# A change to a kernel

A Trainium2 kernel in raw Bass. Each change is traced through the code before it is run; then its result is given, and at the end why.

## The inputs

From the reference program:

~~~python
D_MODEL = 1024
BATCH = 1
SEQ = 256
DEPTH = 2
DN_HEADS = 8
DN_DK = 128
DN_DV = 128
DN_CONV = 4
DN_CHUNK = 64
SB_HEADS = 8
SB_DH = 64
SB_BLOCK = 128
D_FF = 3584
N_EXPERTS = 8
TOP_K = 2
MOE_BLOCK = 128
EPS = 1e-6
N_DENSE = (DEPTH + 1) // 2
N_MOE = DEPTH // 2
N_BRANCH = 2
DN_QK = DN_HEADS * DN_DK
DN_V = DN_HEADS * DN_DV
SB_W = SB_HEADS * SB_DH
_WIDTHS = (2 * DN_QK + DN_V, DN_V, DN_HEADS, DN_HEADS, SB_W, SB_W, SB_W, N_BRANCH * D_MODEL)
IN_COLS = sum(_WIDTHS)
SPLIT_AT = tuple(int(s) for s in np.cumsum(_WIDTHS)[:-1])
DEPTH_2 = 1
N_MEM = 256
SSD_D_INNER = D_MODEL
SSD_HEAD_DIM = 64
SSD_HEADS = SSD_D_INNER // SSD_HEAD_DIM
SSD_GROUPS = 4
SSD_HEADS_PER_GROUP = SSD_HEADS // SSD_GROUPS
SSD_STATE = 128
SSD_CONV = 4
SSD_CHUNK = 128
SSD_CONV_DIM = SSD_D_INNER + 2 * SSD_GROUPS * SSD_STATE
DIL_PAIRS = ((128, 1), (512, 4), (2048, 16))
DIL_HEADS_PER_GROUP = 4
DIL_HEAD_DIM = 64
DIL_HEADS = len(DIL_PAIRS) * DIL_HEADS_PER_GROUP
MEM_HEADS = 4
OFF_Z = 0
def setup_inputs(seed=0):
    out = dict(first_inputs(seed))
    for name, value in second_inputs(seed + 1).items():
        if name != "x":
            out[name + "_2"] = value
    return out
def setup_inputs(seed=0):
    import zlib
    import numpy as np
    out = dict(_drawn_inputs(seed))
    spreads = {}
    factors = {'dn_out_norm': 2.702,
     'router_b': 3.534,
     'dil_q_norm_w_2': 5.625,
     'dil_k_norm_w_2': 4.982,
     'mem_norm_w_2': 5.187,
     'mem_q_norm_w_2': 7.384,
     'mem_k_norm_w_2': 6.007,
     'ssd_conv_b_2': 8.0,
     'ssd_d_2': 8.0,
     'ssd_norm_w_2': 5.355,
     'norm_ffn_w_2': 3.814}
    for name, (base, spread) in spreads.items():
        noise = np.random.default_rng([zlib.crc32(name.encode()), seed]).standard_normal(out[name].shape)
        drawn = base * np.exp(spread * noise) if base else spread * noise
        out[name] = __import__('jax').numpy.asarray(drawn.astype(out[name].dtype))
    for name, factor in factors.items():
        out[name] = (out[name] * factor).astype(out[name].dtype)
    return out
~~~

## The kernel

This version passes the check below. Parts that the changes do not touch are left out, as marked.

~~~python
from contextlib import ExitStack
import numpy as np
import concourse.bass as bass
from concourse import mybir
F32 = mybir.dt.float32
U32 = mybir.dt.uint32
I32 = mybir.dt.int32
ALU = mybir.AluOpType
ACT = mybir.ActivationFunctionType
AX = mybir.AxisListType
P = 128
T = 256
TT = T // P
D = 1024
KC = D // P
EPS = 1e-6
NEG = -1.0e30
R = 3
SLOT = 4096
NSIG = 24
L = 2
# ... lines 22 to 43 left out
NK = 128
TOPK = 16
def constants():
# ... lines 47 to 49 left out
    cols = {
# ... lines 51 to 104 left out
class Kern:
    def __init__(self, nc, ctx, a):
        self.nc, self.ctx, self.a = nc, ctx, a
        self.banks = [[ctx.enter_context(nc.semaphore(f"stage{p}_signal{i}")) for i in range(NSIG)] for p in range(2)]
        self.stage_no = 0
        self.loaded = [ctx.enter_context(nc.semaphore(f"weights_loaded{s}")) for s in range(R)]
        self.used = ctx.enter_context(nc.semaphore("weights_used"))
# ... lines 112 to 114 left out
        self.ps = ctx.enter_context(nc.psum_tensor("psum_all", [P, 8, 512], F32))
        self.issued = 0
    def sb(self, name, shape, dt=F32, ctx=None):
        return (ctx or self.ctx).enter_context(self.nc.sbuf_tensor(name, shape, dt))
    def add_group(self, name, n, loads, each=1):
        g0 = len(self.value)
# ... lines 121 to 125 left out
    def load_value(self, g, it=0, each=1):
        return self.value[g] + it * (16 * each)
    def issue(self, sp, upto):
        upto = min(upto, len(self.value))
        for name, g0, n, loads, each in self.groups:
# ... lines 131 to 133 left out
            def one(q, it, g0=g0, loads=loads):
                g = g0 + q
                wait = it * R + (g - R + 1)
                if not isinstance(wait, int) or wait > 0:
                    sp.wait_ge(self.used, wait)
                for dst, src in loads(q, it, self.ring[:, g % R]):
                    sp.dma_start(dst, src).then_inc(self.loaded[g % R], 16)
# ... lines 141 to 155 left out
    def stage(self, name):
        return Stage(self, name)
class Stage:
    def __init__(self, k, name):
        self.k, self.name = k, name
    def __enter__(self):
        k = self.k
        self.ctx = ExitStack()
        self.sems = iter(k.banks[k.stage_no % 2])
        self.block = self.ctx.enter_context(k.nc.Block())
# ... lines 166 to 169 left out
    def signals(self, n):
        return [next(self.sems) for _ in range(n)]
    def clear_last(self, pool):
        for s in self.cleared:
            pool.sem_clear(s)
    def __exit__(self, *e):
        return self.ctx.__exit__(*e)
def over_rounds(eng, n, body):
# ... lines 178 to 183 left out
        for it in range(full):
# ... lines 185 to 190 left out
def linear(k, group, n, h, dest, blk0, each=1, ahead=R):
    g0 = k.start[group]
    with k.stage(group) as st:
        block = st.block
        psum_free, copied = st.signals(2)
        @block.gpsimd
        def _(pool):
            st.clear_last(pool)
        @block.sync
        def _(sp):
            k.issue(sp, g0 + n + ahead)
        @block.tensor
        def _(pe):
            def panel(q, it):
                s = (g0 + q) % R
                pe.wait_ge(k.loaded[s], k.load_value(g0 + q, it, each))
                pe.wait_ge(psum_free, it * R + (q + 1))
                w = k.ring[:, s].rearrange("p (c n) -> p c n", c=KC)
# ... lines 209 to 212 left out
                mm.then_inc(k.used, 1)
            over_rounds(pe, n, panel)
        @block.scalar
        def _(act):
            act.sem_inc(psum_free, R)
            def panel(q, it):
                s = (g0 + q) % R
                act.wait_ge(k.used, it * R + (g0 + q + 1))
                src = k.ps[:, 2 * s:2 * s + 2, :].rearrange("p b (j t) -> p (b j) t", j=2)
                act.activation(dest[:, bass.ds(it * (4 * R) + (blk0 + 4 * q), 4)], src, ACT.Copy).then_inc(psum_free, 1)
            over_rounds(act, n, panel)
# ... lines 224 to 227 left out
def place_rows(ps, rows, p0=0):
    return ps[p0:p0 + rows, :, :].rearrange("p b (j t) -> p (b j) t", j=2)
PARAMS = [
    (0, 0, 48, "ada_b0", "ada_b", 0), (0, 48, 8, "norm_mix0", "norm_mix", 0), (0, 56, 8, "norm_ffn0", "norm_ffn", 0),
    (0, 64, 1, "out_norm0", "dn_out_norm", 0), (0, 65, 8, "c", "c", 0), (0, 73, 8, "final_norm", "final_norm", None),
    (1, 0, 48, "ada_b1", "ada_b", 1), (1, 48, 8, "norm_mix1", "norm_mix", 1), (1, 56, 8, "norm_ffn1", "norm_ffn", 1),
# ... lines 234 to 240 left out
def prologue(k):
    a = k.a
    with ExitStack() as ctx:
# ... lines 244 to 246 left out
        with k.stage("prologue") as st:
            block = st.block
            in_tables, in_rows, in_x, rows_zero, turned, moved, exp_a = st.signals(7)
            n_rows = [0]
            @block.gpsimd
            def _(pool):
                pool.memset(rows[:], 0.0).then_inc(rows_zero, 1)
            @block.sync
            def _(sp):
                sp.dma_start(k.tables[:], a["table_main"]).then_inc(in_tables, 16)
                sp.dma_start(xrow[:], a["x"][0].rearrange("(i p) d -> p i d", p=P)).then_inc(in_x, 16)
                k.issue(sp, R)
# ... lines 259 to 262 left out
                for tile, r0, n, name, src, layer in PARAMS:
                    v = a[src] if layer is None else a[src][layer]
                    v = v.rearrange("j (b p) -> (j b) p", p=P) if len(v.shape) == 2 else v.rearrange("(b p) -> b p", p=P)
                    load(rows[r0:r0 + n, tile, :], v)
                    k.col_at[name] = (tile, r0)
# ... lines 268 to 270 left out
                for r, src in ((82, "mem_q_norm_w_2"), (85, "mem_k_norm_w_2")):
                    for i, (c0, w0, n) in enumerate(((0, 0, 128), (0, 128, 64), (64, 0, 64), (0, 64, 128))):
                        row = r + (0, 1, 1, 2)[i]
                        load(rows[row:row + 1, 4, c0:c0 + n], a[src][:, w0:w0 + n])
                load(skip[:], a["ssd_d_2"].to_broadcast([P, SSH]))
                k.col_at.update(dil_q=(4, 80), dil_k=(4, 81), mem_q=(4, 82), mem_k=(4, 85), ssd_d=(4, 88))
                for l in range(L):
# ... lines 278 to 282 left out
                load(k.wdt[:], a["w_in_2"][0].rearrange("(c p) n -> p c n", p=P)[:, :, DT0:DT0 + 16])
                load(k.wrt[:], a["router_w"][0].rearrange("(c p) n -> p c n", p=P))
                load(k.rb[:], a["router_b"])
                sp.wait_ge(in_rows, n_rows[0])
            @block.tensor
            def _(pe):
                pe.wait_ge(in_tables, 16)
                pe.wait_ge(in_x, 16)
                for c in range(KC):
                    for i in range(TT):
                        mm = pe.transpose(half(k.ps, c)[:, i * P:(i + 1) * P], xrow[:, i, c * P:(c + 1) * P], k.ident)
                mm.then_inc(turned, 1)
                pe.wait_ge(in_rows, n_rows[0])
                for i in range(NPT):
                    mm = pe.transpose(k.ps[:, 4 + i // 4, (i % 4) * P:(i % 4 + 1) * P], rows[:, i, :], k.ident)
                mm.then_inc(turned, 1)
            @block.scalar
            def _(act):
                act.wait_ge(turned, 1)
                act.activation(k.xT[:], place_rows(k.ps, P)[:, 0:KC], ACT.Copy).then_inc(moved, 1)
                act.wait_ge(turned, 2)
                act.activation(k.cols[:, 0:4], k.ps[:, 4, :].rearrange("p (i r) -> p i r", i=4), ACT.Copy).then_inc(moved, 1)
                act.activation(k.cols[:, 4:5], k.ps[:, 5:6, 0:P], ACT.Copy).then_inc(moved, 1)
                act.wait_ge(moved, 3)
                act.activation(k.c_act[:], k.col("c", 0, 8), ACT.Silu).then_inc(moved, 1)
                act.wait_ge(in_rows, n_rows[0])
                for e in range(2):
                    act.activation(k.cols[64 * e:64 * e + 64, 4, 88:96],
                                   skip[64 * e:64 * e + 64].rearrange("p (b e) -> p e b", e=2)[:, e], ACT.Copy).then_inc(moved, 1)
                for n, i in ((DNH, 0), (DNH, 2), (SSH, 4)):
                    act.activation(k.nega[0:n, i:i + 1], k.hp[0:n, i:i + 1], ACT.Exp).then_inc(exp_a, 1)
            @block.vector
            def _(dve):
                dve.wait_ge(exp_a, 3)
                for n, i in ((DNH, 0), (DNH, 2), (SSH, 4)):
                    ins = dve.tensor_scalar(k.nega[0:n, i:i + 1], k.nega[0:n, i:i + 1], -1.0, None, ALU.mult)
                ins.then_inc(moved, 1)
# ... lines 320 to 363 stand in the diff
        rs = k.sb(f"rs_{name}", [P, T], ctx=ctx)
        with k.stage(name) as st:
            block = st.block
            squared, summed, mean, root, chain, done = st.signals(6)
            @block.gpsimd
            def _(pool):
                st.clear_last(pool)
            @block.scalar
            def _(act):
                for c in range(0, KC, 2):
                    act.activation(sq[:, c:c + 2], src[:, c:c + 2], ACT.Square).then_inc(squared, 1)
                act.wait_ge(mean, 1)
                act.activation(rs[:], rs[:], ACT.Sqrt).then_inc(root, 1)
            @block.tensor
            def _(pe):
                for c in range(KC):
                    pe.wait_ge(squared, c // 2 + 1)
                    mm = pe.matmul(half(k.ps, 0), k.ones, sq[:, c], start=(c == 0), stop=(c == KC - 1))
                mm.then_inc(summed, 1)
            @block.vector
            def _(dve):
                link = Chain(dve, chain)
                dve.wait_ge(summed, 1)
                dve.tensor_scalar(rs[:], half(k.ps, 0), 1.0 / D, EPS, ALU.mult, ALU.add).then_inc(mean, 1)
                dve.wait_ge(root, 1)
                link(dve.reciprocal(rs[:], rs[:]))
                link(dve.tensor_tensor(out[:], src[:], row_bc(rs[:], KC), ALU.mult))
                for c in range(KC):
                    if shift is None:
                        dve.tensor_scalar(out[:, c], out[:, c], scale[:, c:c + 1], None, ALU.mult).then_inc(done, 1)
                    else:
                        dve.tensor_scalar(out[:, c], out[:, c], scale[:, c:c + 1], shift[:, c:c + 1],
                                          ALU.mult, ALU.add).then_inc(done, 1)
def head_gates(k, name, w, n, ia, cols_g, rows_g, cols_b=None, rows_b=None, whole=False, out_b=None, keep=None):
    with ExitStack() as ctx:
        z = k.sb(f"z_{name}", [SSH, T], ctx=ctx)
        sp_ = k.sb(f"softplus_{name}", [SSH, T], ctx=ctx)
# ... lines 401 to 403 left out
        with k.stage(name) as st:
            block = st.block
            projected, biased, act_chain, logged, dve_chain, sums, turned, turned_out, spread, moved, has_beta = st.signals(11)
# ... lines 407 to 411 left out
            def _(pool):
                st.clear_last(pool)
            @block.tensor
            def _(pe):
# ... lines 416 to 422 left out
                for m, (tile, _, _) in enumerate(made):
                    for i in range(TT):
                        mm = pe.transpose(k.ps[:, 2, (2 * m + i) * n:(2 * m + i + 1) * n], tile[0:n, i * P:(i + 1) * P], k.ident[0:n, 0:n])
# ... lines 426 to 428 left out
                for m, (tile, _) in enumerate(rowed):
                    for hh in range(0, n, 4):
                        if done >= 2:
                            pe.wait_ge(moved, done - 1)
                        for e in range(4):
                            mm = pe.matmul(half(k.ps, 8 + 4 * (done % 2) + e), k.ident[0:n, hh + e:hh + e + 1].to_broadcast([n, P]),
# ... lines 435 to 438 left out
            def _(dve):
# ... lines 440 to 442 left out
                dve.tensor_scalar(z[0:n], half(k.ps, 0)[0:n], k.hp[0:n, ia + 1:ia + 2], None, ALU.add).then_inc(biased, 1)
                dve.wait_ge(logged, 1)
                link(dve.scalar_tensor_tensor(sp_[0:n], z[0:n], 0.0, sp_[0:n], ALU.max, ALU.add))
                link(dve.tensor_scalar(z[0:n], sp_[0:n], k.nega[0:n, ia:ia + 1], None, ALU.mult))
                if whole:
                    dve.tensor_tensor_scan(g[0:n], one[0:n], z[0:n], 0.0, ALU.mult, ALU.add).then_inc(sums, 1)
                else:
                    for i in range(TT):
                        ts = slice(i * P, (i + 1) * P)
                        ins = dve.tensor_tensor_scan(g[0:n, ts], one[0:n, ts], z[0:n, ts], 0.0, ALU.mult, ALU.add)
                    ins.then_inc(sums, 1)
                dve.wait_ge(turned, 1)
                for m, (_, cols, _) in enumerate(made):
                    dve.tensor_copy(cols[:], k.ps[:, 2, 2 * m * n:(2 * m + 2) * n].rearrange("p (i h) -> p i h", i=TT)).then_inc(turned_out, 1)
            @block.scalar
            def _(act):
# ... lines 459 to 467 left out
                for m, (_, rows) in enumerate(rowed):
                    for hh in range(0, n, 4):
                        act.wait_ge(spread, done + 1)
                        act.activation(rows[:, hh:hh + 4], place_rows(k.ps, P)[:, 8 + 4 * (done % 2):12 + 4 * (done % 2)], ACT.Copy).then_inc(moved, 1)
                        done += 1
def conv_silu(k, name, blk0, n, conv, bias=None):
    with ExitStack() as ctx:
        tmp = k.sb(f"tmp_{name}", [P, 2, T], ctx=ctx)
        with k.stage(name) as st:
            block = st.block
            tmp_free, step, tmp_ready = st.signals(3)
            tile, r0 = k.col_at[conv]
            @block.gpsimd
            def _(pool):
                st.clear_last(pool)
            @block.vector
            def _(dve):
                with dve.Fori(0, n // 2) as it:
                    for q in range(2):
                        x = k.proj[:, bass.ds(it * 2 + (blk0 + q), 1)]
                        y = tmp[:, q:q + 1]
                        def tap(j, q=q, it=it):
                            return k.cols[:, tile, bass.ds(it * 2 + (r0 + j * n + q), 1)]
                        dve.wait_ge(tmp_free, it * 2 + (q + 1))
                        dve.tensor_scalar(y, x, tap(3), None, ALU.mult).then_inc(step, 1)
                        for s in range(1, 4):
                            dve.wait_ge(step, it * 6 + (3 * q + s))
                            dve.scalar_tensor_tensor(y[:, :, s:T], x[:, :, 0:T - s], tap(3 - s), y[:, :, s:T],
                                                     ALU.mult, ALU.add).then_inc(step if s < 3 else tmp_ready, 1)
            @block.scalar
            def _(act):
                act.sem_inc(tmp_free, 2)
                with act.Fori(0, n // 2) as it:
                    for q in range(2):
                        act.wait_ge(tmp_ready, it * 2 + (q + 1))
                        b = 0.0 if bias is None else k.cols[:, k.col_at[bias][0], bass.ds(it * 2 + (k.col_at[bias][1] + q), 1)]
                        act.activation(k.proj[:, bass.ds(it * 2 + (blk0 + q), 1)], tmp[:, q:q + 1], ACT.Silu, bias=b).then_inc(tmp_free, 1)
def unit_rows(k, name, specs, ones):
    with ExitStack() as ctx:
        sq = k.sb(f"sq_{name}", [P, 8, T], ctx=ctx)
        with k.stage(name) as st:
            block = st.block
            squared, summed, mean, root, chain, done = st.signals(6)
            @block.gpsimd
            def _(pool):
                st.clear_last(pool)
            @block.scalar
            def _(act):
                for i, (b0, n, factor, eps, w) in enumerate(specs):
                    if i:
                        act.wait_ge(done, i)
                    act.activation(sq[:, 0:n], k.proj[:, b0:b0 + n], ACT.Square).then_inc(squared, 1)
                    act.wait_ge(mean, i + 1)
                    act.activation(sq[:, 0:n], sq[:, 0:n], ACT.Sqrt).then_inc(root, 1)
            @block.tensor
            def _(pe):
                for i, (b0, n, factor, eps, w) in enumerate(specs):
                    pe.wait_ge(squared, i + 1)
                    for c in range(0, n, 2):
                        mm = pe.matmul(k.ps[:, c // 2, :], ones, sq[:, c:c + 2], start=True, stop=True)
                    mm.then_inc(summed, 1)
            @block.vector
            def _(dve):
                link = Chain(dve, chain)
                for i, (b0, n, factor, eps, w) in enumerate(specs):
                    dve.wait_ge(summed, i + 1)
                    dve.tensor_scalar(sq[:, 0:n], place_rows(k.ps, P)[:, 0:n], factor, eps, ALU.mult, ALU.add).then_inc(mean, 1)
# ... lines 535 to 541 left out
def delta_rule(k, l):
    H = DNH
    SYS = [(c, hh) for c in range(TT) for hh in (0, 4)]
    with ExitStack() as ctx:
# ... lines 546 to 561 left out
        with k.stage(f"delta_products{l}") as st:
# ... lines 563 to 565 left out
            def _(pool):
                st.clear_last(pool)
            @block.sync
            def _(sp):
                sp.dma_start(level[:], k.a["table_level"].rearrange("p (n t) -> p n t", n=7)).then_inc(in_level, 16)
                sp.wait_ge(in_level, 16)
# ... lines 572 to 587 left out
            def _(dve):
# ... lines 589 to 592 left out
                for g, (c, hh) in enumerate(SYS):
                    for e in range(4):
                        dve.scalar_tensor_tensor(decay[:, g, e], grow[:, hh + e, c * P:(c + 1) * P], gcol[:, c, hh + e:hh + e + 1],
                                                 k.neg_le, ALU.subtract, ALU.add).then_inc(spread, 1)
# ... lines 597 to 615 left out
            def _(act):
                act.wait_ge(facs, 1)
                for c in range(2):
                    act.activation(fac[:, c], fac[:, c], ACT.Exp).then_inc(facs_e, 1)
                for g in range(4):
                    act.wait_ge(spread, 4 * g + 4)
                    act.activation(decay[:, g], decay[:, g], ACT.Exp).then_inc(decayed, 1)
                act.activation(grow[:, :, P:T], grow[:, :, P:T], ACT.Exp).then_inc(ends, 1)
        mt = k.proj[:, V0:V0 + 8].rearrange("p b (j t) -> p (b j) t", j=2).rearrange("p (g e) t -> p g e t", g=4)
        px = k.proj[:, K0:K0 + 8].rearrange("p b (j t) -> p (b j) t", j=2).rearrange("p (g e) t -> p g e t", g=4)
        with k.stage(f"delta_inverse{l}") as st:
# ... lines 627 to 631 left out
            def _(pool):
                st.clear_last(pool)
            @block.vector
            def _(dve):
                for g in range(4):
                    for x in (xi, xt):
                        dve.tensor_copy(x[:, g], row_bc(k.ident, 4)).then_inc(started, 1)
# ... lines 639 to 685 left out
            def _(act):
                for n in range(28):
                    act.wait_ge(right, n + 1)
                    if n >= 4:
                        act.wait_ge(both, n - 4 + 1)
                    act.activation(px[:, n % 4], bank(n % 2), ACT.Copy).then_inc(copied, 1)
# ... lines 692 to 694 left out
        with k.stage(f"delta_outputs{l}") as st:
# ... lines 696 to 700 left out
            def _(pool):
                st.clear_last(pool)
# ... lines 703 to 725 left out
            def _(act):
                act.wait_ge(first, 1)
                act.activation(v0[:, 0], banks(0), ACT.Copy).then_inc(first_out, 1)
                act.wait_ge(first, 2)
                act.activation(nw, banks(2), ACT.Copy, scale=-1.0).then_inc(first_out, 1)
                act.wait_ge(second, 1)
                act.activation(s1, banks(4), ACT.Copy).then_inc(second_out, 1)
                act.wait_ge(third, 1)
                act.activation(v0[:, 1], banks(0), ACT.Copy).then_inc(third_out, 1)
                act.wait_ge(second, 2)
                act.activation(o4[:, :, :, 0:P], banks(6), ACT.Copy).then_inc(second_out, 1)
                act.wait_ge(fourth, 1)
                act.activation(o4[:, :, :, P:T], banks(2), ACT.Copy).then_inc(third_out, 1)
    with ExitStack() as ctx:
        sq = k.sb(f"sq_out{l}", [P, 8, T], ctx=ctx)
        with k.stage(f"delta_norm{l}") as st:
# ... lines 742 to 745 left out
            def _(pool):
                st.clear_last(pool)
            @block.scalar
            def _(act):
                act.activation(sq[:], k.o[:, 0:8], ACT.Square).then_inc(squared, 1)
                act.activation(z, z, ACT.Silu).then_inc(squared, 1)
                act.wait_ge(mean, 1)
                act.activation(sq[:], sq[:], ACT.Sqrt).then_inc(root, 1)
            @block.tensor
            def _(pe):
                pe.wait_ge(squared, 1)
                for c in range(4):
                    mm = pe.matmul(k.ps[:, c, :], k.ones, sq[:, 2 * c:2 * c + 2], start=True, stop=True)
                mm.then_inc(summed, 1)
            @block.vector
            def _(dve):
                link = Chain(dve, chain)
                dve.wait_ge(summed, 1)
                dve.tensor_scalar(sq[:], place_rows(k.ps, P)[:, 0:8], 1.0 / P, EPS, ALU.mult, ALU.add).then_inc(mean, 1)
# ... lines 765 to 770 left out
def to_tokens(k, name, blk0, n, out):
    with k.stage(name) as st:
        turned, moved = st.signals(2)
        block = st.block
        @block.gpsimd
        def _(pool):
            st.clear_last(pool)
        @block.tensor
        def _(pe):
            for b in range(n):
                for i in range(TT):
                    mm = pe.transpose(place_rows(k.ps, P)[:, b, i * P:(i + 1) * P], k.proj[:, blk0 + b, i * P:(i + 1) * P], k.ident)
                mm.then_inc(turned, 1)
        @block.scalar
        def _(act):
            act.wait_ge(turned, n)
            for i in range(TT):
                act.activation(out[:, i].rearrange("p (b d) -> p b d", b=n), place_rows(k.ps, P)[:, 0:n, i * P:(i + 1) * P], ACT.Copy).then_inc(moved, 1)
def stick_breaking(k, l):
    W = T + P
    with ExitStack() as ctx:
# ... lines 792 to 796 left out
        with k.stage(f"sb_heads{l}") as st:
            block = st.block
            scored, z_ready, act_chain, logged, dve_chain, summed_in, summed, shifted, attn, out_ready, out_taken = st.signals(11)
            H = SBH
# ... lines 801 to 803 left out
            def _(pool):
                st.clear_last(pool)
            @block.tensor
            def _(pe):
# ... lines 808 to 822 left out
                def mix(h):
# ... lines 824 to 826 left out
                    r0 = 64 * (h % 2)
# ... lines 828 to 838 left out
            def _(dve):
# ... lines 840 to 848 left out
                def third(h):
# ... lines 850 to 852 left out
                    dve.tensor_tensor(diag(zz), diag(zz), row_bc(k.neg_lt, 2), ALU.add).then_inc(shifted, 1)
# ... lines 854 to 861 left out
            def _(act):
# ... lines 863 to 876 left out
                def take(b):
                    act.wait_ge(out_ready, 2 * b + 2)
                    act.activation(k.o[:, 8 + b], k.ps[:, 4 + b % 2, 0:T], ACT.Copy).then_inc(out_taken, 1)
# ... lines 880 to 886 left out
def branches(k, name, parts, gates, wout, gate):
    n_all = sum(len(p) for p, _ in parts) + 2
    first = parts[0][0][0][0]
    with ExitStack() as ctx:
        merged = k.sb(f"merged_{name}", [P, KC, T], ctx=ctx)
        tmp = k.sb(f"tmp_{name}", [P, KC, T], ctx=ctx)
        with k.stage(name) as st:
# ... lines 894 to 896 left out
            def _(pool):
                st.clear_last(pool)
            @block.sync
            def _(sp):
                k.issue(sp, first + n_all + R)
# ... lines 902 to 904 left out
            def _(act):
                for i in range(len(parts)):
                    act.activation(gate_of(i), gate_of(i), ACT.Sigmoid).then_inc(opened, 1)
# ... lines 908 to 910 left out
            def _(pe):
                for i, (panels, src0) in enumerate(parts):
# ... lines 913 to 915 left out
                    if wide:
                        total = sum(p[1] for p in panels)
                        if total > 4 or len(panels) > 1:
                            for g, kb in panels:
                                pe.wait_ge(k.loaded[g % R], k.value[g])
                        else:
                            pe.wait_ge(k.loaded[panels[0][0] % R], k.value[panels[0][0]])
# ... lines 923 to 930 left out
                        mm.then_inc(k.used, len(panels))
                    else:
                        for m, (g, _) in enumerate(panels):
                            pe.wait_ge(k.loaded[g % R], k.value[g])
# ... lines 935 to 939 left out
                            mm.then_inc(k.used, 1)
                pe.wait_ge(taken, len(parts))
                for m in range(2):
                    g = wout + m
                    pe.wait_ge(k.loaded[g % R], k.value[g])
# ... lines 945 to 949 left out
                    mm.then_inc(k.used, 1)
            @block.vector
            def _(dve):
                link = Chain(dve, chain)
                n_used = first
                for i, (panels, _) in enumerate(parts):
                    n_used += len(panels)
                    dve.wait_ge(k.used, n_used)
# ... lines 958 to 961 left out
                    else:
                        dve.wait_ge(taken, i)
                        link(dve.tensor_tensor(tmp[:], ps, gate_of(i), ALU.mult))
                        dve.tensor_tensor(merged[:], merged[:], tmp[:], ALU.add).then_inc(taken, 1)
                for j in range(KC):
                    dve.wait_ge(k.used, n_used + 1 + j // 4)
# ... lines 968 to 972 left out
def swiglu(k, group, experts, gate, weight=None):
    g0 = k.start[group]
    F = FF // 512
    with ExitStack() as ctx:
# ... lines 977 to 979 left out
        with k.stage(group) as st:
# ... lines 981 to 984 left out
            def _(pool):
                st.clear_last(pool)
                pool.memset(zero[:], 0.0).then_inc(zeroed, 1)
# ... lines 988 to 996 left out
            def _(sp):
# ... lines 998 to 1003 left out
                def rnd(e, f):
                    for q in range(R):
                        slot = k.ring[:, (g0 + q) % R]
                        sp.wait_ge(k.used, (e * F + f) * R + (g0 + q - R + 1))
# ... lines 1008 to 1013 left out
                        sp.dma_start(dst, src).then_inc(k.loaded[(g0 + q) % R], 16)
# ... lines 1015 to 1022 left out
            def _(pe):
# ... lines 1024 to 1026 left out
                def rnd(e, f):
                    it = e * F + f
                    for q in range(2):
                        pe.wait_ge(k.loaded[(g0 + q) % R], k.load_value(g0 + q, it))
# ... lines 1031 to 1037 left out
                    pe.wait_ge(k.loaded[(g0 + 2) % R], k.load_value(g0 + 2, it))
                    w2 = k.ring[:, (g0 + 2) % R].rearrange("p (b n) -> p b n", b=4)
                    for j in range(4):
# ... lines 1041 to 1044 left out
                        if j == 0:
                            mm.then_inc(k.used, 2)
                        if j == 3:
                            mm.then_inc(k.used, 1)
# ... lines 1049 to 1062 left out
            def _(dve):
                def rnd(e, f):
                    it = e * F + f
                    for j in range(4):
                        dve.wait_ge(silued, it * 4 + (j + 1))
                        dve.wait_ge(k.used, it * R + g0)
                        if weight is None:
                            dve.tensor_tensor(act_t[:, j:j + 1], s[:, j:j + 1], half(k.ps, 2 * j + 1).unsqueeze(1), ALU.mult).then_inc(hidden, 1)
                        else:
                            dve.tensor_tensor(s[:, j:j + 1], s[:, j:j + 1], half(k.ps, 2 * j + 1).unsqueeze(1), ALU.mult).then_inc(weighed, 1)
                            dve.wait_ge(weighed, it * 4 + (j + 1))
                            dve.tensor_tensor(act_t[:, j:j + 1], s[:, j:j + 1], weight[:, bass.ds(e, 1)], ALU.mult).then_inc(hidden, 1)
                over(dve, rnd)
                dve.wait_ge(out_done, 1)
                for j in range(KC):
                    dve.scalar_tensor_tensor(k.xT[:, j], acc[j], gate[:, j:j + 1], k.xT[:, j], ALU.mult, ALU.add).then_inc(chain, 1)
def router(k, weight):
    with ExitStack() as ctx:
# ... lines 1081 to 1088 left out
        with k.stage("router") as st:
# ... lines 1090 to 1092 left out
            def _(pool):
                st.clear_last(pool)
# ... lines 1095 to 1111 left out
            def _(dve):
# ... lines 1113 to 1127 left out
                dve.tensor_tensor(wt[:], wt[:], w2[:], ALU.add).then_inc(weighed, 1)
            @block.scalar
            def _(act):
                act.wait_ge(apart, 1)
                act.activation(pr[:, :, 1], pr[:, :, 1], ACT.Exp).then_inc(exped, 1)
                act.wait_ge(turned, 1)
                act.activation(wr[:], k.ps[0:NE, 2, 0:T], ACT.Copy).then_inc(turned_out, 1)
                act.wait_ge(spread, 1)
                act.activation(weight[:], place_rows(k.ps, P)[:, 8:16], ACT.Copy).then_inc(moved, 1)
def memory_keys(k, mk, mv):
    with ExitStack() as ctx:
        mt = k.sb("memT", [P, KC, T], ctx=ctx)
        with ExitStack() as c2:
            rows = k.sb("mem_rows", [P, TT, D], ctx=c2)
            with k.stage("memory_load") as st:
# ... lines 1143 to 1145 left out
                def _(pool):
                    st.clear_last(pool)
                @block.sync
                def _(sp):
                    sp.dma_start(rows[:], k.a["mem_2"][0].rearrange("(i p) d -> p i d", p=P)).then_inc(in_mem, 16)
                @block.tensor
                def _(pe):
                    pe.wait_ge(in_mem, 16)
                    for c in range(KC):
                        for i in range(TT):
                            mm = pe.transpose(half(k.ps, c)[:, i * P:(i + 1) * P], rows[:, i, c * P:(c + 1) * P], k.ident)
                    mm.then_inc(turned, 1)
                @block.scalar
                def _(act):
                    act.wait_ge(turned, 1)
                    act.activation(mt[:], place_rows(k.ps, P)[:, 0:KC], ACT.Copy).then_inc(moved, 1)
# ... lines 1162 to 1167 left out
        with k.stage("memory_k_move") as st:
            moved, = st.signals(1)
            @st.block.gpsimd
            def _(pool):
                st.clear_last(pool)
            @st.block.scalar
            def _(act):
                act.activation(mk[:], k.proj[:, 0:6], ACT.Copy).then_inc(moved, 1)
# ... lines 1176 to 1180 left out
        def _(pool):
            st.clear_last(pool)
        @st.block.sync
        def _(sp):
            sp.dma_start(dst, k.a[name]).then_inc(in_table, 16)
            sp.wait_ge(in_table, 16)
def memory_unit(k, name, b0, w, masks):
    with ExitStack() as ctx:
        sq = k.sb(f"sq_{name}", [P, 6, T], ctx=ctx)
        with k.stage(name) as st:
# ... lines 1191 to 1193 left out
            def _(pool):
                st.clear_last(pool)
            @block.scalar
            def _(act):
                act.activation(sq[:], k.proj[:, b0:b0 + 6], ACT.Square).then_inc(squared, 1)
                act.wait_ge(mean, 1)
                act.activation(sq[:], sq[:], ACT.Sqrt).then_inc(root, 1)
# ... lines 1201 to 1210 left out
            def _(dve):
                link = Chain(dve, chain)
                dve.wait_ge(summed, 1)
                dve.tensor_scalar(sq[:], place_rows(k.ps, P)[:, 0:6], 1.0 / MD, EPS, ALU.mult, ALU.add).then_inc(mean, 1)
# ... lines 1215 to 1219 left out
def ssd(k):
    W = T + P
    with ExitStack() as ctx:
# ... lines 1223 to 1229 left out
        with k.stage("ssd_products") as st:
# ... lines 1231 to 1233 left out
            def _(pool):
                st.clear_last(pool)
# ... lines 1236 to 1246 left out
            def _(dve):
                dve.wait_ge(turned, 1)
                for i in range(TT):
                    src = place_rows(k.ps, P)[:, 0:8, i * P:(i + 1) * P].rearrange("p b (h e) -> p b h e", h=2)
                    dt = dtcol[:, i].rearrange("p (b h) -> p b h", b=8).unsqueeze(3).to_broadcast([P, 8, 2, 64])
                    dve.tensor_tensor(xdt[:, i].rearrange("p (b h e) -> p b h e", b=8, h=2), src, dt, ALU.mult).then_inc(moved, 1)
            @block.scalar
            def _(act):
                act.wait_ge(multiplied, 1)
                act.activation(cb[:], k.ps[:, 4:8, 0:W], ACT.Copy).then_inc(moved, 1)
        dec = k.sb("ssd_decay", [P, 4, W], ctx=ctx)
        with k.stage("ssd_heads") as st:
            block = st.block
            spread, placed, exped, chain, weights, out_ready, out_taken = st.signals(7)
            H = SSH
            @block.gpsimd
            def _(pool):
                st.clear_last(pool)
            @block.tensor
            def _(pe):
                def row(h):
                    if h >= 2:
                        pe.wait_ge(placed, 3 * (h - 1))
                    pe.matmul(k.ps[:, h % 2, 0:T], k.ident[0:SSH, h:h + 1].to_broadcast([SSH, P]), g[:], start=True, stop=True).then_inc(spread, 1)
                def mix(h):
# ... lines 1272 to 1274 left out
                    r0 = 64 * (h % 2)
# ... lines 1276 to 1284 left out
            def _(dve):
                def place(h):
# ... lines 1287 to 1291 left out
                    dve.scalar_tensor_tensor(d[:, 0:P], r[:, 0:P], a0, k.neg_le, ALU.subtract, ALU.add).then_inc(placed, 1)
                    dve.tensor_scalar(d[:, P:T], r[:, P:T], a0, None, ALU.subtract).then_inc(placed, 1)
                    dve.scalar_tensor_tensor(d[:, T:W], r[:, P:T], a1, k.neg_le, ALU.subtract, ALU.add).then_inc(placed, 1)
# ... lines 1295 to 1297 left out
                def take(b):
                    dve.wait_ge(out_ready, 2 * b + 2)
                    dve.scalar_tensor_tensor(k.o[:, b], k.proj[:, XS0 + b], k.col("ssd_d", b, 1), k.ps[:, 4 + b % 2, 0:T],
                                             ALU.mult, ALU.add).then_inc(out_taken, 1)
# ... lines 1302 to 1309 left out
            def _(act):
                for h in range(H):
                    act.wait_ge(placed, 3 * h + 3)
                    act.activation(dec[:, h % 4], dec[:, h % 4], ACT.Exp).then_inc(exped, 1)
    with ExitStack() as ctx:
        sq = k.sb("ssd_sq", [P, 8, T], ctx=ctx)
        rs = k.sb("ssd_rs", [P, 4, T], ctx=ctx)
        with k.stage("ssd_norm") as st:
# ... lines 1318 to 1321 left out
            def _(pool):
                st.clear_last(pool)
            @block.scalar
            def _(act):
                act.activation(z, z, ACT.Silu).then_inc(squared, 1)
                act.wait_ge(gated, 1)
                act.activation(sq[:], k.o[:, 0:8], ACT.Square).then_inc(squared, 1)
                act.wait_ge(mean, 1)
                act.activation(rs[:], rs[:], ACT.Sqrt).then_inc(root, 1)
            @block.tensor
            def _(pe):
                pe.wait_ge(squared, 2)
                for q in range(SSG):
                    for e in range(2):
                        mm = pe.matmul(half(k.ps, q), k.ones, sq[:, 2 * q + e], start=(e == 0), stop=(e == 1))
                mm.then_inc(summed, 1)
            @block.vector
            def _(dve):
# ... lines 1340 to 1344 left out
                dve.tensor_scalar(rs[:], place_rows(k.ps, P)[:, 0:4], 1.0 / (2 * P), EPS, ALU.mult, ALU.add).then_inc(mean, 1)
# ... lines 1346 to 1369 left out
            def _(pool):
                st.clear_last(pool)
            @block.sync
            def _(sp):
                sp.dma_start(posi[:], k.a["positions_2"]).then_inc(in_pos, 16)
            @block.tensor
            def _(pe):
                for c in range(6):
                    pe.matmul(k.ps[:, c, :], k.perm, k.proj[:, DQ0 + 2 * c:DQ0 + 2 * c + 2], start=True, stop=True).then_inc(rotated, 1)
                pe.wait_ge(pos_f, 1)
                pe.matmul(k.ps[:, 7, 0:T], k.ones[0:1, :], posf[:], start=True, stop=True).then_inc(spread, 1)
# ... lines 1381 to 1405 left out
            def _(act):
                act.wait_ge(angled, 1)
                act.activation(sn[:], sn[:], ACT.Sin).then_inc(sined, 1)
                act.activation(cs[:], cs[:], ACT.Sin).then_inc(sined, 1)
def softmax_heads(k, name, n_items, width, score, scale, mask, mix, n_out, dst0):
    WM = max(width(n) for n in range(n_items))
    with ExitStack() as ctx:
        sc = k.sb(f"scores_{name}", [P, 2, WM], ctx=ctx)
# ... lines 1414 to 1421 left out
            def _(pool):
                st.clear_last(pool)
# ... lines 1424 to 1490 left out
def dilated(k):
# ... lines 1492 to 1494 left out
    with ExitStack() as ctx:
# ... lines 1496 to 1510 left out
        def mix(pe, n, pt):
            j, i = n // 2, n % 2
            r0 = 64 * (j % 2)
# ... lines 1514 to 1548 left out
def peer_choice(k, i1t, i2t, gt):
    H = PH
    with ExitStack() as ctx:
        qt = k.sb("peer_q", [P, 2 * H, T], ctx=ctx)
        linear(k, "peer_query", 4, k.h, qt, 0, ahead=2)
        sc = k.sb("peer_scores", [P, TT, 2 * H, NK], ctx=ctx)
# ... lines 1555 to 1561 left out
                def _(pool):
                    st.clear_last(pool)
                @block.sync
                def _(sp):
                    sp.dma_start(kn[:], k.a["peer_sub_keys_2"][0].rearrange("h c k d -> k (h c) d")).then_inc(in_keys, 16)
# ... lines 1567 to 1580 left out
                def _(act):
                    act.wait_ge(turned, 1)
                    act.activation(kt[:], four(0), ACT.Copy).then_inc(moved, 1)
                    for i in range(TT):
                        act.wait_ge(scored, i + 1)
                        act.activation(sc[:, i], four(4 * (1 - i)), ACT.Copy).then_inc(scores_out, 1)
# ... lines 1587 to 1601 left out
            def _(pool):
                st.clear_last(pool)
# ... lines 1604 to 1641 left out
            def _(act):
                act.wait_ge(apart, 1)
                act.activation(top[:], top[:], ACT.Exp).then_inc(exped, 1)
                act.wait_ge(turned, 1)
                for n, out in enumerate((i1t, i2t, gt)):
                    act.activation(out[:], half(k.ps, n), ACT.Copy).then_inc(moved, 1)
            @block.tensor
            def _(pe):
                pe.wait_ge(chosen, 4)
                for n, src in enumerate((key[:, 0], key[:, 1], top[:])):
                    for i in range(TT):
                        mm = pe.transpose(half(k.ps, n)[:, i * P:(i + 1) * P], src[:, i].rearrange("p h r -> p (h r)"), k.ident)
                mm.then_inc(turned, 1)
# ... lines 1655 to 1663 left out
            def _(pool):
                st.clear_last(pool)
# ... lines 1666 to 1686 left out
            def _(act):
                act.sem_inc(moved, 2)
                with act.Fori(0, T // Q) as it:
                    for b in range(2):
                        act.wait_ge(multiplied, it * 2 + b + 3)
                        act.activation(grid[:, :, bass.ds(it * Q + 4 * b, 4)], k.ps[:, b, :].rearrange("p (q j) -> p j q", q=4), ACT.Copy).then_inc(moved, 1)
def peer_experts(k, grid, dt):
    g0 = k.start["peer"]
# ... lines 1695 to 1704 left out
            def _(pool):
                st.clear_last(pool)
                pool.memset(zrow[:], 0.0).then_inc(zeroed, 1)
                pool.memset(zero, 0.0).then_inc(zeroed, 1)
            @block.sync
            def _(sp):
                k.issue(sp, g0 + NP + R)
# ... lines 1712 to 1805 left out
            def _(pool):
                st.clear_last(pool)
            @block.tensor
            def _(pe):
                for i in range(TT):
                    for c in range(KC):
                        mm = pe.transpose(k.ps[:, 2 * i + c // 4, (c % 4) * P:(c % 4 + 1) * P], k.xT[:, c, i * P:(i + 1) * P], k.ident)
                    mm.then_inc(turned, 1)
            @block.scalar
            def _(act):
                for i in range(TT):
                    act.wait_ge(turned, i + 1)
                    act.activation(rows[:, i].rearrange("p (b n) -> p b n", b=2), k.ps[:, 2 * i:2 * i + 2, :], ACT.Copy).then_inc(moved, 1)
            @block.sync
            def _(sp):
                for i in range(TT):
                    sp.wait_ge(moved, i + 1)
                    sp.dma_start(out[0, i * P:(i + 1) * P, :], rows[:, i, :]).then_inc(stored, 16)
                sp.wait_ge(stored, 16 * TT)
def setup(k):
    a = k.a
    k.ring = k.sb("weight_ring", [P, R, SLOT])
    k.xT = k.sb("residual", [P, KC, T])[:]
    k.h = k.sb("hidden_in", [P, KC, T])[:]
    k.cols = k.sb("param_cols", [P, NPT, P])
    k.col_at = {}
    k.mod = k.sb("mod", [P, L, 48])
    k.c_act = k.sb("c_act", [P, KC])
# ... lines 1834 to 1844 left out
    k.ident, k.ones, k.tri_ge, k.ones64 = table("ident"), table("ones"), table("tri_ge"), table("ones64")
    k.neg_le, k.msk_lt, k.neg_lt = table("neg_le"), table("msk_lt"), table("neg_lt")
    k.iota, k.perm, k.inv = table("iota"), table("perm"), table("inv")
    def col(name, i, n):
        tile, r0 = k.col_at[name]
        return k.cols[:, tile, r0 + i:r0 + i + n]
    k.col = col
# ... lines 1852 to 1946 left out
        turned = k.sb("down_turned", [P, KC, P], ctx=ctx)
# ... lines 1948 to 1962 left out
    main, _, level, memh, dil = constants()
    given = {n: np.ascontiguousarray(inputs[n]) for n in _INS}
    given.update(table_main=main, table_level=level, table_memh=memh, table_dil=dil)
# ... lines 1966 to 1973 left out
~~~

## The check

Each version is built for the chip and then run in the instruction-level simulator with its race detector on. The run must end, and the outputs must be finite and agree with the reference within bounds. A version can fail by a data race, a semaphore race, a deadlock, NaN or inf, wrong values, a read of memory that it has not written, or a refusal by the build. The simulator fills memory that was never written with NaN and refuses most reads of bytes that still belong to an earlier tile.

## Change 1, to the kernel above

~~~diff
--- before.py
+++ after.py
@@ -320,44 +320,56 @@
 def modulation(k):
     g0 = k.start["ada0"]
     n = 12
-    with k.stage("modulation") as st:
-        block = st.block
-        psum_free, added, scaled = st.signals(3)
-        @block.gpsimd
-        def _(pool):
-            st.clear_last(pool)
-        @block.sync
-        def _(sp):
-            k.issue(sp, g0 + 2 * n + R)
-        @block.tensor
-        def _(pe):
-            for l in range(L):
-                def panel(q, it, g=g0 + l * n, l=l):
-                    s = (g + q) % R
-                    pe.wait_ge(k.loaded[s], k.load_value(g + q, it))
-                    pe.wait_ge(psum_free, it * R + (l * n + q + 1))
-                    w = k.ring[:, s].rearrange("p (c n) -> p c n", c=KC)
-                    for j in range(4):
+    with ExitStack() as ctx:
+        row = k.sb("mod_row", [1, R, 512], ctx=ctx)
+        with k.stage("modulation") as st:
+            block = st.block
+            row_moved, turned, added, scaled = st.signals(4)
+            @block.gpsimd
+            def _(pool):
+                st.clear_last(pool)
+            @block.sync
+            def _(sp):
+                k.issue(sp, g0 + 2 * n + R)
+            @block.tensor
+            def _(pe):
+                for l in range(L):
+                    def panel(q, it, g=g0 + l * n, l=l):
+                        s = (g + q) % R
+                        pe.wait_ge(k.loaded[s], k.load_value(g + q, it))
+                        pe.wait_ge(row_moved, it * R + (l * n + q + 1))
+                        w = k.ring[:, s].rearrange("p (c n) -> p c n", c=KC)
                         for c in range(KC):
-                            mm = pe.matmul(k.ps[:, s, j:j + 1], w[:, c, j * P:(j + 1) * P], k.c_act[:, c:c + 1],
-                                           start=(c == 0), stop=(c == KC - 1))
-                    mm.then_inc(k.used, 1)
-                over_rounds(pe, n, panel)
-        @block.vector
-        def _(dve):
-            dve.sem_inc(psum_free, R)
-            for l in range(L):
-                def panel(q, it, g=g0 + l * n, l=l):
-                    dve.wait_ge(k.used, it * R + (g + q + 1))
-                    tile, r0 = k.col_at[f"ada_b{l}"]
-                    dve.tensor_tensor(k.mod[:, l, bass.ds(it * (4 * R) + 4 * q, 4)], k.ps[:, (g + q) % R, 0:4],
-                                      k.cols[:, tile, bass.ds(it * (4 * R) + (r0 + 4 * q), 4)], ALU.add).then_inc(psum_free, 1)
-                over_rounds(dve, n, panel)
-            dve.wait_ge(psum_free, 2 * n + R)
-            for l in range(L):
-                for j, w in ((1, "norm_mix"), (4, "norm_ffn")):
-                    sc = k.mod[:, l, 8 * j:8 * j + 8]
-                    dve.scalar_tensor_tensor(sc, sc, 1.0, k.col(f"{w}{l}", 0, 8), ALU.add, ALU.mult).then_inc(scaled, 1)
+                            mm = pe.matmul(k.ps[0:1, s], k.c_act[:, c:c + 1], w[:, c], start=(c == 0), stop=(c == KC - 1))
+                        mm.then_inc(k.used, 1)
+                        pe.wait_ge(row_moved, it * R + (l * n + q + 4))
+                        for j in range(4):
+                            mm = pe.transpose(k.ps[:, 3 + s, j:j + 1], row[0:1, s, j * P:(j + 1) * P], k.ident[0:1, 0:1])
+                        mm.then_inc(turned, 1)
+                    over_rounds(pe, n, panel)
+            @block.scalar
+            def _(act):
+                act.sem_inc(row_moved, R)
+                for l in range(L):
+                    def panel(q, it, g=g0 + l * n, l=l):
+                        s = (g + q) % R
+                        act.wait_ge(k.used, it * R + (g + q + 1))
+                        act.activation(row[0:1, s], k.ps[0:1, s], ACT.Copy).then_inc(row_moved, 1)
+                    over_rounds(act, n, panel)
+            @block.vector
+            def _(dve):
+                for l in range(L):
+                    def panel(q, it, g=g0 + l * n, l=l):
+                        dve.wait_ge(turned, it * R + (l * n + q + 1))
+                        tile, r0 = k.col_at[f"ada_b{l}"]
+                        dve.tensor_tensor(k.mod[:, l, bass.ds(it * (4 * R) + 4 * q, 4)], k.ps[:, 3 + (g + q) % R, 0:4],
+                                          k.cols[:, tile, bass.ds(it * (4 * R) + (r0 + 4 * q), 4)], ALU.add).then_inc(added, 1)
+                    over_rounds(dve, n, panel)
+                dve.wait_ge(added, 2 * n)
+                for l in range(L):
+                    for j, w in ((1, "norm_mix"), (4, "norm_ffn")):
+                        sc = k.mod[:, l, 8 * j:8 * j + 8]
+                        dve.scalar_tensor_tensor(sc, sc, 1.0, k.col(f"{w}{l}", 0, 8), ALU.add, ALU.mult).then_inc(scaled, 1)
 def rms(k, name, src, out, scale, shift=None, upto=0):
     with ExitStack() as ctx:
         sq = k.sb(f"sq_{name}", [P, KC, T], ctx=ctx)
~~~

### Trace

1. The diff, in order.
 - A tile `row` `[1, R, 512]` F32 is allocated around the stage, 6 KiB on a partition.
 - The signals become `row_moved, turned, added, scaled`; `psum_free` goes.
 - PE: the matmul output changes from four `[128,1]` columns of bank `s` to a `[1,512]` row of bank `s`. `k.used` is still incremented once a panel. Then come a second wait and four transposes into bank `3 + s`, columns 0 to 3, with `turned` +1.
 - ScalarE: new, copies the bank `s` row to `row[0:1, s]`, `row_moved` +1, seeded with R = 3.
 - VectorE: reads bank `3 + s` after `turned`, writes `k.mod`, `added` +1. The final wait is `added >= 2 * n`.

2. Operand shapes. `pe.matmul(k.ps[0:1, s], k.c_act[:, c:c + 1], w[:, c], ...)` has stationary [128,1] and moving [128,512], because SLOT 4096 viewed with c = 8 gives n = 512. The result is [1,512] F32, which is 2048 bytes, exactly one bank. The transpose takes `row[0:1, s, j*P:(j+1)*P]` as [1,128] with identity `k.ident[0:1, 0:1]` and gives [128,1]. Input and output are both F32 and the output is in PSUM. The ScalarE copy reads PSUM and writes SBUF, and VectorE takes one PSUM input and one SBUF input. Each operand suits its engine and memory.

3. Is the arithmetic the same? Row element `j*128 + p` is the sum over c and partitions of `c_act` times `w[:, c, j*128 + p]`, and the transpose puts it at partition p, column j. The old code put the same value at the same partition and column. The start flag is on c = 0 and the stop flag on c = 7, one group per bank at a time. The transposes accumulate nothing and sit in other banks, so cleared written-bits there do no harm. The values agree if the accesses are ordered.

4. First-write check. `c_act` comes from the prologue stage. `row[0:1, s]` is written by ScalarE for panel N before the transposes of N, if the second wait holds them. With N = l*12 + it*3 + q, `row_moved` equals 3 plus the copies done. The second wait is `it * R + (l * n + q + 4)` = N + 4, so N + 1 copies are done: panels 0 to N. For N = 0 the value is 4, for N = 13 it is 17, for N = 23 it is 27 = 3 + 24. Each is reached and none is early. Only partition 0 of banks 0 to 2 is written and only partition 0 is read.

5. Is the row bank overwritten while ScalarE reads it? Before its matmuls PE waits for `row_moved >= N + 1`, so N - 2 copies are done, panels 0 to N - 3. Panel N - 3 is the previous user of bank s. N = 0 needs 1 and finds 3; N = 3 needs 4, panel 0 copied; N = 23 needs 24, panels 0 to 20 copied. Bank s is closed on both sides, since ScalarE waits on `k.used` for the matmuls of its own panel.

6. Is `row[0:1, s]` overwritten while PE transposes from it? ScalarE writes panel N + 3 there after `k.used` reaches g0 + N + 4, raised by the last matmul of panel N + 3. That matmul stands after panel N's transposes in the PE stream. The Trainium skill's TensorE page states that MATMULs start and complete in program order, and a transpose is a MATMUL in transpose mode. The reuse is ordered.

7. Can the waits form a cycle? PE raises `k.used` for panel N before its second wait. ScalarE needs only that, and then raises `row_moved`. The sync engine's issue needs `k.used` and raises `k.loaded`. VectorE needs only `turned`. No edge returns to a wait that precedes its own producer. The last counts are `row_moved` 27, `turned` 24 and `added` 24, and `dve.wait_ge(added, 2 * n)` asks for 24. Each signal has a single incrementing engine and grows in that engine's order, so no threshold can be met by a different increment.

8. Is bank `3 + s` overwritten while VectorE reads it? Take s = 0 (with g0 a multiple of 3; another offset only renames the banks). PE transposes panel 0 into bank 3, columns 0 to 3, and raises `turned` to 1. VectorE waits for 1 and reads `k.ps[:, 3, 0:4]`, then raises `added` to 1. PE next uses bank 3 for panel 3. Its waits before that write are: `k.loaded[0]` for panel 3; `row_moved >= 4`; then `row_moved >= 7`. The last means ScalarE copied panels 0 to 3.

9. Does any of those waits carry VectorE's progress? `row_moved` is raised only by ScalarE, whose waits are on `k.used`, raised by PE. `k.loaded` comes from the DMAs, whose issue waits are on `k.used` as well. In the printed text `added` is waited on only by VectorE, once, after both loops. So no path leads from VectorE's read of panel 0 to PE's transposes of panel 3. The removed code had that path: VectorE raised `psum_free` and PE waited on it.

10. A middle and a last trip show the same. Panel 12 (l = 1, it = 0, q = 0) writes bank 3 after `row_moved >= 16`, while VectorE may still be reading panel 9 there, whose `added` would be 10. Panel 23 writes bank 5 after `row_moved >= 27`, with nothing about panel 20. The same bytes, columns 0 to 3 on all 128 partitions, are read by VectorE and written by PE. Under the PSUM page of the Trainium skill, a TensorE write and a VectorE read on one bank and quadrant at once is also a collision.

11. Do the loads or the two other panels between give an order? They give only time: VectorE usually finishes a [128,4] add well before three panels pass. That is not a semaphore edge, and a race detector judges by edges. The distance of three banks lowers the chance of an actual overlap, and with it of wrong numbers.

12. Remaining places. The `scaled` operations read `k.mod` after `added >= 24`, all from VectorE, so the reads follow completed writes. `row` leaves scope after the stage block ends. The 6 KiB is smaller than the 8 KiB `sq` tile that `rms` allocates for itself.

13. Weighing: shapes, values, first writes, row reuse and counts close. The reuse of banks 3 to 5 has no wait on VectorE's read, on every schedule from panel 3 on. The forecast is that the run is stopped for an unordered PE write against a VectorE read of PSUM bank `3 + s`. Wrong values through the same hole are possible but less likely to appear first.

Verdict before the run: it fails with a data race (chance of passing: 4 in 100).

### Result

The version failed with a data race.

~~~text
PsumBankConflict: PSUM bank conflict (core 0): PE WRITE(psum_all) and the earlier DVE READ(psum_all) both use PSUM bank 3, partitions 0-31, and nothing orders them: the earlier instruction is DVE instruction #4 and engine PE is only synchronized with DVE instructions through #3.
Prior Instruction I-467 : DVE TensorTensor out=[dt.float32@mod_set:R[DVE_tmp_474][[96, 128], [1, 4]]] in=[dt.float32@psum_all_set+1536:[[4096, 128], [1, 4]], dt.float32@param_cols_set:R[DVE_tmp_472][[640, 128], [1, 4]]] op=AluOpType.add  update:S[stage1_signal2]++1
Current Instruction I-296 :  PE Matmult wait:S[stage1_signal0]>=R[PE_tmp_293] out=[dt.float32@psum_all_set+1536:[[4096, 128], [1, 1]]] in=[dt.float32@tables_set:[[1153, 1], [1, 1]], dt.float32@mod_row_set:[[1536, 1], [1, 128]]] start_tensor_calc=True stop_tensor_calc=True is_transpose=True tile_size=(32, 128) tile_position=(0, 0) 
~~~

## Trying a fix

Steps 8 and 9 found this fault. PE `I-296`, the transpose of panel 3 into bank 3, waits on `stage1_signal0`, `row_moved`; DVE `I-467`, instruction #4, reads that bank for panel 0 and updates `stage1_signal2`, `added`, on which PE never waits.

~~~diff
--- before.py
+++ after.py
@@ -344,4 +344,5 @@
                         mm.then_inc(k.used, 1)
                         pe.wait_ge(row_moved, it * R + (l * n + q + 4))
+                        pe.wait_ge(added, it * R + (l * n + q + 1))
                         for j in range(4):
                             mm = pe.transpose(k.ps[:, 3 + s, j:j + 1], row[0:1, s, j * P:(j + 1) * P], k.ident[0:1, 0:1])
@@ -359,4 +360,5 @@
             @block.vector
             def _(dve):
+                dve.sem_inc(added, R)
                 for l in range(L):
                     def panel(q, it, g=g0 + l * n, l=l):
@@ -366,5 +368,5 @@
                                           k.cols[:, tile, bass.ds(it * (4 * R) + (r0 + 4 * q), 4)], ALU.add).then_inc(added, 1)
                     over_rounds(dve, n, panel)
-                dve.wait_ge(added, 2 * n)
+                dve.wait_ge(added, 2 * n + R)
                 for l in range(L):
                     for j, w in ((1, "norm_mix"), (4, "norm_ffn")):
~~~

With the seed of 3, `added >= N + 1` means that the reads through panel N - 3 have ended, so the previous reader of bank `3 + s` is done. Panel 0 passes on the seed; panel 23 asks for 24, after panel 20. The final count is 27. VectorE needs only earlier `turned` values, so no cycle arises. The remaining risk is the order of the `row` reuse. Chance of passing: 88 in 100.

The patched version passed the check.

The pass confirms the missing edge and the counts with the seed of 3; the patched version was not run on a chip. The patch cures the fault and orders each transpose group only behind the bank's previous reader. It gives up PE running further ahead of VectorE's adds. That `I-467` and `I-296` are panels 0 and 3 is likely, not shown, since g0 and the order in which the stages run are not printed. No other printed place needs this edit.

## Why change 1 failed

The deciding rule is in the message and on the PSUM page of the Trainium skill: accesses by two engines to one bank and quadrant must be ordered. The removed code had the edge, since VectorE raised `psum_free` after its read and PE waited on it.

On a chip. If the two accesses overlap, the run can end with a collision error and VectorE can read wrong data; a late read can also find the next panel's values.

The trace in hindsight. The forecast was right, by the true cause. Steps 8 and 9 decided it: the reuse of bank `3 + s` is followed to the next user, and no wait carries VectorE's progress.

Step 8 assumed g0 a multiple of 3, which is not printed; the report of bank 3 fits it. Step 11's timing of the add is a guess. The failing run reached the conflict, so it did not test the final values. The patched version passed the check with the same one-row matmul, transposes and `row` reuse, which bears out steps 2 to 6.

To carry over. When a change gives a PSUM bank a new reader on another engine, check that the writer's waits lead back to the end of that read before the bank comes round again, either by the reader's own signal or through an engine that has itself waited on it; a signal from an engine that never waited on the reader does not stand in for it.
